# A change to a kernel

A Trainium2 kernel in raw Bass. Each change is traced through the code before it is run; then its result is given, and at the end why.

## The inputs

From the reference program:

~~~python
D_MODEL = 1024
BATCH = 1
SEQ = 256
DEPTH = 2
N_META = 16
D_CONV = 512
CONV_A_WIDTH = 3
DN_HEADS = 4
DN_HEAD_DIM = 128
DN_DIM = DN_HEADS * DN_HEAD_DIM
DN_CONV_WIDTH = 4
DN_CHUNK = 64
D_MIX = D_CONV + DN_DIM
IN_DIM = 3 * D_CONV + 4 * DN_DIM + 2 * DN_HEADS
SWA_HEADS = 16
SWA_KV_HEADS = 4
SWA_HEAD_DIM = 64
SWA_WINDOW = 128
SWA_BLOCK = 128
D_FF = 2816
FFN_CONV_WIDTH = 3
EPS = 1e-6
N_EVEN = (DEPTH + 1) // 2
N_ODD = DEPTH // 2
N_HEADS = 16
HEAD_DIM = D_MODEL // N_HEADS
D_FF_2 = 4 * D_MODEL
N_MIXERS = 2
N_A_LAYERS = (DEPTH + 1) // 2
N_B_LAYERS = DEPTH // 2
NUM_BUCKETS = 32
MAX_DISTANCE = 128
MOBA_BLOCK = 256
MOBA_TOPK = 3
MOBA_Q_CHUNK = 64
DSA_Q_LORA = 256
DSA_KV_LORA = 256
IDX_HEADS = 8
IDX_DIM = 64
DSA_TOPK_MAX = 256
DSA_Q_CHUNK = 128
DSA_IN_DIM = DSA_Q_LORA + DSA_KV_LORA + IDX_DIM + IDX_HEADS
NEG = -1e30
_drawn_inputs = setup_inputs
def setup_inputs(seed=0):
    out = dict(first_inputs(seed))
    for name, value in second_inputs(seed + 1).items():
        if name != "x":
            out[name + "_2"] = value
    return out
def setup_inputs(seed=0):
    import zlib
    import numpy as np
    out = dict(_drawn_inputs(seed))
    spreads = {}
    factors = {'swa_q_norm_w': 5.555,
     'swa_k_norm_w': 5.458,
     'swa_sinks': 8.0,
     'dsa_g_q_2': 3.002,
     'dsa_g_kv_2': 4.969}
    for name, (base, spread) in spreads.items():
        noise = np.random.default_rng([zlib.crc32(name.encode()), seed]).standard_normal(out[name].shape)
        drawn = base * np.exp(spread * noise) if base else spread * noise
        out[name] = __import__('jax').numpy.asarray(drawn.astype(out[name].dtype))
    for name, factor in factors.items():
        out[name] = (out[name] * factor).astype(out[name].dtype)
    return out
~~~

## The kernel

This version passes the check below. Parts that the changes do not touch are left out, as marked.

~~~python
from contextlib import ExitStack
import numpy as np
import concourse.bass as bass
from concourse import mybir
F32 = mybir.dt.float32
F32R = mybir.dt.float32r
ALU = mybir.AluOpType
ACT = mybir.ActivationFunctionType
AX_X = mybir.AxisListType.X
P = 128
D = 1024
KD = D // P
META = 16
SEQ = 256
T = META + SEQ
DFF = 2816
DFF2 = 4096
GATES = DFF // P
EPS = 1e-6
NEG = -1e30
GONE = -3e38
TOPK = 64
HEADS = 16
HD = 64
BUCKETS = 32
CH = ((0, META), (META, P), (META + P, P))
# ... lines 27 to 38 left out
RING = 4
BANKS = 4
AHEAD = 3
# ... lines 42 to 51 left out
    at, out = 0, {}
# ... lines 53 to 60 left out
        self.name, self.tiles, self.chunks = name, tiles, chunks
        self.per_tile, self.per_piece = per_tile, per_piece
        self.piece0, self.tile0 = piece0, tile0
# ... lines 64 to 67 left out
    for name, tiles, chunks, per_tile, per_piece in LINEARS:
# ... lines 69 to 72 left out
LIN, NPIECES = plan()
WIDTHS = [lin.width for lin in LIN.values() for _ in range(lin.pieces)]
IN_UP = 3
def build(nc, x_t, weights, params_d, consts_d, rel_scratch, out_t, last=None, dump=None):
    ctx = ExitStack()
    with ctx:
        sems = {}
        def S(name):
            if name not in sems:
                sems[name] = ctx.enter_context(nc.semaphore(name))
            return sems[name]
# ... lines 84 to 86 left out
        top, where = [0], {}
        def place(at, name, shape, dt=F32):
            n = 1
            for s in shape[1:]:
                n *= s
            assert at + n <= words, (name, at + n, words)
            return nc.alloc_sbuf_tensor_at(name, shape, dt, offset=base + 4 * at), at + (n + 7) // 8 * 8
# ... lines 94 to 102 left out
        x_at = top[0]
        x_hi = sb("x_hi", [P, KD, T], F32R)
        x_lo = sb("x_lo", [P, KD, T], F32R)
        y_hi = sb("y_hi", [P, KD, T], F32R)
        y_lo = sb("y_lo", [P, KD, T], F32R)
# ... lines 108 to 114 left out
        gb = sb("gb", [P, 2, IN_UP + T])
        cb = sb("cb", [P, 2, T])
        sg = sb("sg", [P, 2, T])
        vr = sb("vr", [P, 2, T])
        av = sb("av", [P, 2, T])
        small = sb("small", [P, 64])
        relv = sb("relv", [HEADS, VLEN])
        u_at = top[0]
        u_end = words
        a_hi, at = place(u_at, "a_hi", [P, GATES, T], F32R)
        a_lo, _ = place(at, "a_lo", [P, GATES, T], F32R)
        m_hi, at = place(u_at, "m_hi", [P, DFF2 // P, SEQ], F32R)
        m_lo, _ = place(at, "m_lo", [P, DFF2 // P, SEQ], F32R)
# ... lines 128 to 139 left out
        def prm_col(name, j=0, n=P):
            a = PARAM_AT[name][0] + j
            return prm[0:n, a:a + 1] if isinstance(a, int) else prm[0:n, bass.ds(a, 1)]
        bank = [ctx.enter_context(nc.psum_tensor(f"bank{i}", [P, 512], F32)) for i in range(8)]
        ident = C("ident")
# ... lines 145 to 149 left out
        evac_done = S("evac_done")
# ... lines 151 to 195 left out
        def act_round(act, g, i=0, step=RING):
            if g >= END_PIECE:
                return
            slot, turn = at_piece(g, i, step)
            act.wait_ge(landed[slot], 16 * (g // RING + 1) + i * (16 * step // RING))
            if g >= RING:
                act.wait_ge(piece_used, g - RING + 1 + i * step)
            nc.scalar.activation(w_hi[:, slot, 0:WIDTHS[g]], raw[:, slot, 0:WIDTHS[g]],
                                 ACT.Copy).then_inc(hi_ready, 1)
        def dve_rest(dve, g, i=0, step=RING):
            if g >= END_PIECE:
                return
            slot, _ = at_piece(g, i, step)
            dve.wait_ge(hi_ready, g + 1 + i * step)
            nc.vector.tensor_tensor(w_lo[:, slot, 0:WIDTHS[g]], raw[:, slot, 0:WIDTHS[g]],
                                    w_hi[:, slot, 0:WIDTHS[g]].bitcast(F32),
                                    ALU.subtract).then_inc(lo_ready, 1)
        def wait_tile(eng, lin, t, i=0, step=0):
# ... lines 214 to 219 stand in the diff
            out = tile_bank(lin, t)[:, 0:n]
            if lin.tile0 + t >= BANKS:
                pe.wait_ge(evac_done, lin.tile0 + t - BANKS + 1 + i * step)
            for q in range(lin.per_tile):
                g = lin.piece0 + t // lin.per_piece * lin.per_tile + q
                slot = g % RING
                pe.wait_ge(lo_ready, g + 1 + i * (step * lin.per_tile // lin.per_piece))
                k = lin.chunks // lin.per_tile
                for c in range(k):
                    w0 = (t % lin.per_piece * k + c) * P
                    whi, wlo = w_hi[:, slot, w0:w0 + P], w_lo[:, slot, w0:w0 + P]
                    chunk = q * k + c
                    if ready is not None:
                        ready(chunk)
                    xh, xl = inputs(lin.name, chunk)
                    end = chunk == lin.chunks - 1
                    nc.tensor.matmul(out, whi, xh, start=(chunk == 0), stop=False)
                    nc.tensor.matmul(out, whi, xl, start=False, stop=False)
                    mm = nc.tensor.matmul(out, wlo, xh, start=False, stop=end)
                if t % lin.per_piece == lin.per_piece - 1:
                    mm.then_inc(piece_used, 1)
        def norm_sum(pe, name):
            k = NORMS[name]
            a, n = (META, SEQ) if name in SECOND or name == "final" else (0, T)
# ... lines 244 to 251 stand in the diff
                elif name in A0:
                    pe.wait_ge(a_lo_ready, A0[name] + c + 1)
                elif name == "dsa_kv":
# ... lines 255 to 261 stand in the diff
                    nc.tensor.matmul(bank[7][0:HEADS, 0:VLEN],
                                     prm[0:BUCKETS, PARAM_AT["rel"][0]:PARAM_AT["rel"][0] + HEADS],
# ... lines 264 to 277 stand in the diff
            k = NORMS[name]
            n = SEQ if name in SECOND or name == "final" else T
            act.wait_ge(ms_done, k + 1)
            nc.scalar.activation(std[:, 0:n], bank[4][:, 0:n], ACT.Sqrt, bias=eps[:, 0:1],
                                 scale=1.0 / D).then_inc(std_done, 1)
# ... lines 283 to 291 left out
        def act_x_hi(act, name, c):
            nc.scalar.activation(x_hi[:, c, :], h[:, c, :], ACT.Copy,
                                 scale=norm_w(name, c)).then_inc(x_hi_ready, 1)
# ... lines 295 to 300 left out
        def pool_link(pool, ins):
            pool_count[0] += 1
            ins.then_inc(pool_own, 1)
            pool.wait_ge(pool_own, pool_count[0])
        def pool_squares(pool, c):
            if c == 0:
                ins = nc.gpsimd.tensor_tensor(acc[:], h[:, c, :], h[:, c, :], ALU.mult)
            else:
                pool_link(pool, nc.gpsimd.tensor_tensor(sq[:], h[:, c, :], h[:, c, :], ALU.mult))
                ins = nc.gpsimd.tensor_tensor(acc[:], acc[:], sq[:], ALU.add)
            if c == KD - 1:
                ins.then_inc(acc_done, 1)
# ... lines 313 to 315 left out
        def dve_link(dve, ins):
            dve_count[0] += 1
            ins.then_inc(dve_own, 1)
            dve.wait_ge(dve_own, dve_count[0])
        def act_link(act, ins):
            act_count[0] += 1
            ins.then_inc(act_own, 1)
# ... lines 323 to 363 left out
        def dve_gated(dve, name):
# ... lines 365 to 386 left out
            def slot_b(j, i):
# ... lines 388 to 394 left out
                nc.vector.tensor_tensor(vr[:, j % 2, :], tile_bank(lin, 2 * j + 1)[:, 0:T], rstd[:],
                                        ALU.mult).then_inc(evac_done, 1)
                dve.wait_ge(S("tap2_done"), p0 + j + 1 + 2 * i)
                nc.vector.scalar_tensor_tensor(out=cb[:, j % 2, :], in0=g[:, IN_UP - 2:IN_UP - 2 + T],
                                               scalar=conv_w(name, 0, j + 2 * i), in1=cb[:, j % 2, :],
                                               op0=ALU.mult, op1=ALU.add).then_inc(S("conv_done"), 1)
# ... lines 401 to 405 left out
        def act_gated(act, name):
# ... lines 407 to 409 left out
            def high(j, i):
                act.wait_ge(a_ready, p0 + j + 1 + 2 * i)
                nc.scalar.activation(a_hi[:, j + 2 * i, :], av[:, j % 2, :],
                                     ACT.Copy).then_inc(a_hi_ready, 1)
# ... lines 414 to 419 left out
            def slot_b(j, i):
                act_round(act, lin.piece0 + 2 * j + 1 + AHEAD, i, 4)
                act.wait_ge(evac_done, lin.tile0 + 2 * j + 1 + 4 * i)
                nc.scalar.activation(cb[:, j % 2, :], gb[:, j % 2, IN_UP:], ACT.Copy,
                                     scale=conv_w(name, 2, j + 2 * i)).then_inc(S("tap_done"), 1)
                if j:
                    high(j - 1, i)
            def silu(j, i):
                act.wait_ge(S("conv_done"), p0 + j + 1 + 2 * i)
                nc.scalar.activation(sg[:, j % 2, :], cb[:, j % 2, :],
                                     ACT.Silu).then_inc(S("silu_done"), 1)
# ... lines 431 to 433 left out
        (qkv, zs, expb, decb, betab, a_t, qk_t, dm, bt, bv, braw, ba, g1, g2, g3, l2s, l2r, colsb,
         ecol, negc, dlast, kdc, glast) = U([
            ("qkv", [P, 12, T]), ("zs", [P, 4, T]), ("expb", [P, 4, T]), ("decb", [P, 4, T]),
            ("betab", [P, 4, T]), ("a_t", [P, 3, 512]), ("qk_t", [P, 3, 512]), ("dm", [P, 3, 512]),
            ("bt", [P, 3, 512]), ("bv", [P, 3, 512]), ("braw", [36, T]), ("ba", [36, T]),
            ("g1", [36, T]), ("g2", [36, T]), ("g3", [36, T]), ("l2s", [8, T]), ("l2r", [8, T]),
            ("colsb", [P, 3, 36]), ("ecol", [P, 3, 4]), ("negc", [P, 3, 4]), ("dlast", [P, 3, 4]),
            ("kdc", [P, 3, 4]), ("glast", [P, 3, 4])], u_at)
# ... lines 442 to 455 stand in the diff
        A0_TILE = 17
        def mix_slots(eng, slot):
            for t in range(4):
                slot(t, 0)
            with eng.Fori(0, QKV // 4 - 1) as i:
                for t in range(4, 8):
# ... lines 462 to 469 stand in the diff
        p_done = [S(f"p_done{n}") for n in range(3)]
        p_ready = [S(f"p_ready{n}") for n in range(3)]
        y_done = [S(f"y_done{n}") for n in range(3)]
        xt_ready = [S(f"xt_ready{n}") for n in range(3)]
# ... lines 474 to 482 stand in the diff
                g = gb[:, t % 2, :]
                dve.wait_ge(S("mix_tap3"), t + 1 + 4 * i)
                for tap, done in ((2, S("mix_tap2")), (1, S("mix_tap1")), (0, S("mix_conv"))):
                    nc.vector.scalar_tensor_tensor(
                        out=cb[:, t % 2, :], in0=g[:, tap:tap + T], scalar=dn_w(tap, t + 4 * i),
                        in1=cb[:, t % 2, :], op0=ALU.mult, op1=ALU.add).then_inc(done, 1)
                    if tap:
                        dve.wait_ge(done, t + 1 + 4 * i)
            def slot(t, i):
# ... lines 492 to 497 left out
                nc.vector.tensor_tensor(gb[:, t % 2, IN_UP:], tile_bank(lin, t)[:, 0:T], rstd[:],
                                        ALU.mult).then_inc(evac_done, 1)
            def plain(t, dst, n=P):
# ... lines 501 to 506 stand in the diff
                                    ALU.add).then_inc(S("rel_ready"), 1)
# ... lines 508 to 515 stand in the diff
            dve_link(dve, nc.vector.tensor_tensor(g3[0:4, :], g3[0:4, :], g2[0:4, :], ALU.add))
            dve_link(dve, nc.vector.tensor_scalar(g3[0:4, :], g3[0:4, :], small[0:4, 0:1], -1.0,
                                                  ALU.mult, ALU.mult))
            dve.wait_ge(S("cleared"), 2)
            for t0, c in CH:
                nc.vector.tensor_tensor_scan(ba[0:4, t0:t0 + c], C("ones", 4)[:, 0:1].to_broadcast([4, c]),
                                             g3[0:4, t0:t0 + c], 0.0, ALU.mult,
# ... lines 523 to 561 stand in the diff
                for hd in range(4):
                    ins = nc.vector.tensor_scalar(dm[0:c, n, hd * c:(hd + 1) * c], decb[0:c, hd, t0:t0 + c],
                                                  colsb[0:c, n, hd:hd + 1], 0.0, ALU.subtract, ALU.min)
                ins.then_inc(S("diff_ready"), 1)
                nc.vector.tensor_copy(dlast[:, n, :], decb[:, :, t0 + c - 1]).then_inc(S("dlast_ready"), 1)
# ... lines 567 to 572 left out
            for f in range(8):
                dve.wait_ge(S("bc_done"), 8 + f + 1)
                if f == 0:
# ... lines 576 to 582 stand in the diff
                dve.wait_ge(S("gram_done"), 2 * n + 1)
                dve_link(dve, nc.vector.tensor_tensor(a_t[0:c, n, 0:w], bank[n][0:c, 0:w], dm[0:c, n, 0:w],
                                                      ALU.mult))
                a3 = a_t[0:c, n, 0:w].rearrange("p (h c) -> p h c", h=4)
                dve_link(dve, nc.vector.tensor_tensor(a3, a3, betab[0:c, :, t0:t0 + c], ALU.mult))
                nc.vector.tensor_tensor(a3, a3, C("strict", c)[:, 0:c].unsqueeze(1).to_broadcast([c, 4, c]),
                                        ALU.mult).then_inc(S("a_t_ready"), 1)
                dve.wait_ge(S("gram_done"), 2 * n + 2)
                dve_link(dve, nc.vector.tensor_tensor(qk_t[0:c, n, 0:w], bank[5 + n][0:c, 0:w],
                                                      dm[0:c, n, 0:w], ALU.mult))
# ... lines 593 to 613 stand in the diff
                if n:
                    dve.wait_ge(S("ks_done"), n)
                    for hd in range(4):
                        hs = slice(hd * P, (hd + 1) * P)
                        ins = nc.vector.scalar_tensor_tensor(
                            out=rr[0:c, hs], in0=bank[0][0:c, hs], scalar=negc[0:c, n, hd:hd + 1],
                            in1=bv[0:c, n, hs], op0=ALU.mult, op1=ALU.add)
                    ins.then_inc(S("r_ready"), 1)
                if n < 2:
                    dve.wait_ge(S("su_done"), n + 1)
# ... lines 624 to 634 stand in the diff
            dve.wait_ge(S("z_ready"), 4)
            for hd in range(4):
                nc.vector.scalar_tensor_tensor(out=zs[:, hd, :], in0=oT[:, hd, :], scalar=prm_col("dn_norm"),
                                               in1=zs[:, hd, :], op0=ALU.mult,
# ... lines 639 to 642 left out
            for hd in range(4):
                dve.wait_ge(S("on_bc"), hd + 1)
                nc.vector.tensor_tensor(zs[:, hd, :], zs[:, hd, :], bank[4 + hd][:, 0:T],
                                        ALU.mult).then_inc(S("y_ready"), 1)
            for hd in range(4):
                y_low(dve, "mix_out", 4 + hd, zs[:, hd, :])
        def y_low(dve, name, c, y, a=0, n=T):
            dve.wait_ge(y_hi_ready, Y0[name] + c + 1)
            nc.vector.tensor_tensor(y_lo[:, c, a:a + n], y, y_hi[:, c, a:a + n].bitcast(F32),
                                    ALU.subtract).then_inc(y_lo_ready, 1)
        def act_mix(act, name):
            lin = LIN[name]
            def silu(t, i):
                act.wait_ge(S("mix_conv"), t + 1 + 4 * i)
                nc.scalar.activation(qkv[:, t + 4 * i, :], cb[:, t % 2, :],
                                     ACT.Silu).then_inc(S("mix_silu"), 1)
# ... lines 659 to 666 left out
            def tap3(t, i):
                act.wait_ge(evac_done, lin.tile0 + t + 1 + 4 * i)
                if t > 1:
                    act.wait_ge(S("mix_silu"), t - 1 + 4 * i)
                nc.scalar.activation(cb[:, t % 2, :], gb[:, t % 2, IN_UP:], ACT.Copy,
                                     scale=dn_w(3, t + 4 * i)).then_inc(S("mix_tap3"), 1)
# ... lines 673 to 677 left out
            act.wait_ge(evac_done, lin.tile0 + BA + 1)
            act_link(act, nc.scalar.activation(g1[0:4, :], braw[0:4, :], ACT.Abs,
                                               bias=prm_col("dt_bias", 0, 4)))
            act_link(act, nc.scalar.activation(g1[0:4, :], g1[0:4, :], ACT.Exp, scale=-1.0))
# ... lines 682 to 711 stand in the diff
            nc.scalar.activation(glast[:], dlast[:], ACT.Exp).then_inc(S("exps_ready"), 1)
            act.wait_ge(S("dlast_ready"), 4)
            act_link(act, nc.scalar.activation(kdc[:], kdc[:], ACT.Exp))
            for n, (t0, c) in enumerate(CH):
# ... lines 716 to 741 stand in the diff
                act.wait_ge(S("ot_done"), n + 1)
                nc.scalar.activation(oT[:, :, t0:t0 + c], bank[2][:, 0:4 * c].rearrange(
                    "p (h c) -> p h c", h=4), ACT.Copy).then_inc(S("o_ready"), 1)
            act.wait_ge(S("on_sum"), 1)
            nc.scalar.activation(l2s[0:4, :], bank[5][0:4, 0:T], ACT.Sqrt, bias=eps[0:4, 0:1],
                                 scale=1.0 / P).then_inc(S("on_std"), 1)
            for hd in range(4):
                y_high(act, "mix_out", 4 + hd, zs[:, hd, :], 5 + hd)
        def p_of(n):
            return pb0[:, :] if n == 0 else pb[:, n - 1, :]
        def y_high(act, name, c, y, count, a=0, n=T):
            act.wait_ge(S("y_ready"), count)
            nc.scalar.activation(y_hi[:, c, a:a + n], y, ACT.Copy).then_inc(y_hi_ready, 1)
        def pool_mix(pool, name):
            nc.gpsimd.memset(ba[:], 0.0).then_inc(S("cleared"), 1)
            nc.gpsimd.memset(colsb[:], 0.0).then_inc(S("cleared"), 1)
            for f in range(8):
# ... lines 759 to 768 stand in the diff
            for level, n in INVERSE:
                t0, c = CH[n]
                w = 4 * c
                if level == 1:
                    pool.wait_ge(S("a_t_ready"), n + 1)
                elif level == 2:
                    pool.wait_ge(xt_ready[n], 1)
                else:
                    pool.wait_ge(p_done[n], level - 1)
                m = C("levels", c)[:, (level - 1) * P:(level - 1) * P + c]
# ... lines 779 to 788 stand in the diff
                                      start=(f == 0), stop=(f == 7))
            mm.then_inc(S("l2_sum"), 1)
            pe.wait_ge(S("rows_ready"), 4)
            for n, (t0, c) in enumerate(CH):
# ... lines 793 to 800 stand in the diff
                    pe.wait_ge(S("bc_read"), b - 8 + 1)
                    if b == 8:
# ... lines 803 to 811 stand in the diff
                    for hd in range(4):
                        k_ap = qkv[:, 4 + hd, t0:t0 + c]
# ... lines 814 to 827 stand in the diff
                for n in (1, 2, 0):
                    if level > LEVELS[n]:
                        continue
                    t0, c = CH[n]
                    pbank = INV_BANKS[n][0]
                    if level == 1:
# ... lines 834 to 840 stand in the diff
                            pe.wait_ge(p_ready[n], 1)
                        else:
# ... lines 843 to 851 stand in the diff
                    t0, c = CH[n]
                    pe.wait_ge(p_ready[n], level)
                    p = p_of(n)
# ... lines 855 to 863 stand in the diff
                if n:
                    pe.wait_ge(S("state_ready"), n)
                    for hd in range(4):
                        mm = nc.tensor.matmul(bank[0][0:c, hd * P:(hd + 1) * P], qkv[:, 4 + hd, t0:t0 + c],
                                              state[:, n - 1, hd, :], start=True, stop=True)
                    mm.then_inc(S("ks_done"), 1)
                    pe.wait_ge(S("r_ready"), n)
# ... lines 871 to 877 stand in the diff
                if n < 2:
                    if n == 0:
# ... lines 880 to 886 stand in the diff
                    pe.wait_ge(S("o_ready"), n)
                    pe.wait_ge(S("qd_ready"), 1)
                else:
                    pe.wait_ge(xt_ready[2], LEVELS[2])
                for hd in range(4):
# ... lines 892 to 895 left out
                    mm = nc.tensor.matmul(out, vn[0:c, hd * P:(hd + 1) * P],
                                          qk_t[0:c, n, hd * c:(hd + 1) * c], start=(n == 0), stop=True)
                mm.then_inc(S("ot_done"), 1)
            pe.wait_ge(S("osq_ready"), 1)
            for hd in range(4):
                mm = nc.tensor.matmul(bank[5][0:4, 0:T], C("head128")[:, 7 - hd:11 - hd],
                                      qkv[:, 8 + hd, :], start=(hd == 0), stop=(hd == 3))
            mm.then_inc(S("on_sum"), 1)
# ... lines 904 to 907 left out
        def store_rounds(eng, lin, slot, rounds_static=1):
# ... lines 909 to 911 left out
            rounds = lin.tiles // 4 - rounds_static
# ... lines 913 to 918 left out
        def dve_store(dve, name, dst, scaled=0):
            lin = LIN[name]
            n = cols(name)[1]
            def slot(t, i):
# ... lines 923 to 926 left out
                if t < scaled:
                    nc.vector.scalar_tensor_tensor(out=dst[:, t + 4 * i, :], in0=tile_bank(lin, t)[:, 0:n],
                                                   scalar=HD ** -0.5, in1=rstd[:, 0:n], op0=ALU.mult,
                                                   op1=ALU.mult).then_inc(evac_done, 1)
                else:
                    nc.vector.tensor_tensor(dst[:, t + 4 * i, :], tile_bank(lin, t)[:, 0:n],
                                            rstd[:, 0:n], ALU.mult).then_inc(evac_done, 1)
# ... lines 934 to 959 left out
        def att_pe(pe, at, before=None):
            s = at.s
            for step in range(HEADS + 3):
# ... lines 963 to 985 left out
                if 0 <= u < HEADS:
# ... lines 987 to 991 left out
                    off = META if at.sink else 0
# ... lines 993 to 997 left out
                    for cuts, base_, q0 in ((at.cuts_b, 3 * P if at.sink else 2 * P, off),
                                            (at.cuts_a, 0, off + P)):
                        for j, (c0, c, chunk) in enumerate(cuts):
                            mm = nc.tensor.matmul(ob[r, q0:q0 + P], at.v(u, chunk, c),
# ... lines 1002 to 1006 left out
        def att_dve(dve, at, rests=(), extra=None):
# ... lines 1008 to 1276 left out
        sqd, _ = place(u_at + 18 * SEQ, "sqd", [P, 4, SEQ])
        hs2, after = place(u_at + 18 * SEQ + 4 * SEQ, "hs2", [2, SEQ])
        hr2, _ = place(after, "hr2", [2, SEQ])
        rl, _ = place(u_at + 34 * SEQ + 2 * D + HEADS * 2 * P, "rl", [P, 2, 3 * P])
# ... lines 1281 to 1559 left out
    for level in range(7):
# ... lines 1561 to 1581 left out
    lin = LIN[name]
# ... lines 1583 to 1596 left out
    at = [sum(sizes[:i]) for i in range(len(sizes) + 1)]
# ... lines 1598 to 1629 left out
        at, n = PARAM_AT[name]
# ... lines 1631 to 1670 left out
~~~

## The check

Each version is built for the chip and then run in the instruction-level simulator with its race detector on. The run must end, and the outputs must be finite and agree with the reference within bounds. A version can fail by a data race, a semaphore race, a deadlock, NaN or inf, wrong values, a read of memory that it has not written, or a refusal by the build. The simulator fills memory that was never written with NaN and refuses most reads of bytes that still belong to an earlier tile.

## Change 1, to the kernel above

~~~diff
--- before.py
+++ after.py
@@ -214,6 +214,8 @@
             pieces = (t // lin.per_piece + 1) * lin.per_tile
             eng.wait_ge(piece_used, lin.piece0 + pieces + i * (step * lin.per_tile // lin.per_piece))
         def tile_bank(lin, t):
+            if lin is LIN["mix_in"] and t >= SIDE0:
+                return bank[BANKS - 1]
             return bank[(lin.tile0 + t) % BANKS]
         def pe_tile(pe, lin, t, i=0, step=0, ready=None):
             a, n = cols(lin.name)
@@ -244,8 +246,9 @@
             pe.wait_ge(acc_done, k + 1)
             nc.tensor.matmul(bank[4][:, 0:n], C("ones"), acc[:, a:a + n], start=True,
                              stop=True).then_inc(ms_done, 1)
-        def pe_linear(pe, name):
+        def pe_linear(pe, name, tiles=None):
             lin = LIN[name]
+            tiles = tiles or lin.tiles
             def ready(c):
                 if name in NORMS:
                     pe.wait_ge(x_lo_ready, 8 * NORMS[name] + c + 1)
@@ -255,7 +258,7 @@
                     pe.wait_ge(y_lo_ready, Y0["dsa_q"] + 2 + c + 1)
                 else:
                     pe.wait_ge(y_lo_ready, Y0[name] + c + 1)
-            for t in range(min(4, lin.tiles)):
+            for t in range(min(4, tiles)):
                 pe_tile(pe, lin, t, ready=ready if t == 0 else None)
                 if name == "mix_in" and t == 2:
                     pe.wait_ge(loaded, 16)
@@ -264,14 +267,14 @@
                                      C("onehot", BUCKETS), start=True, stop=True).then_inc(S("rel_done"), 1)
                 if t == (2 if name == "mix_in" else 0) and name in NORMS:
                     norm_sum(pe, name)
-            rounds = lin.tiles // 4 - 1
+            rounds = tiles // 4 - 1
             if lin.per_piece == 1 and rounds > 0:
                 with pe.Fori(0, rounds) as i:
                     for t in range(4):
                         pe_tile(pe, lin, 4 + t, i, 4)
-                rest = range(4 * (rounds + 1), lin.tiles)
+                rest = range(4 * (rounds + 1), tiles)
             else:
-                rest = range(4, lin.tiles)
+                rest = range(4, tiles)
             for t in rest:
                 pe_tile(pe, lin, t)
         def act_std(act, name):
@@ -442,14 +445,17 @@
         squares_at = u_at + 12 * T + 4 * 4 * T
         sqb, _ = place(squares_at, "sqb", [P, 8, T])
         kd, _ = place(squares_at + 2 * 3 * 512, "kd", [P, 3, 512])
-        oT, _ = place(u_at + 12 * T + 2 * 4 * T, "oT", [P, 4, T])
+        oT = place(where[y_hi.name] + 4 * T, "oT", [P, 4, T])[0]
         pb, _ = place(u_at + 12 * T + 3 * 4 * T, "pb", [P, 2, 512])
         state, _ = place(squares_at + 3 * 3 * 512, "state", [P, 2, 4, P])
-        xm, at = place(x_at, "xm", [P, 3, 512])
-        xt, at = place(at, "xt", [P, 3, 512])
-        rr, at = place(at, "rr", [P, 512])
+        xm, _ = place(u_at + 8 * T, "xm", [P, 2, 512])
+        xt, _ = place(u_at + 12 * T + 2 * 4 * T, "xt", [P, 2, 512])
+        rr, at = place(where[y_lo.name] + 4 * T, "rr", [P, 512])
         vn, _ = place(at, "vn", [P, 512])
-        pb0, _ = place(squares_at + 5 * 3 * 512 + 3 * T, "pb0", [META, 4 * META])
+        gates_at = squares_at + 5 * 3 * 512 + 2 * T
+        xm0, _ = place(gates_at, "xm0", [META, 4 * META])
+        pb0, _ = place(gates_at + T, "pb0", [META, 4 * META])
+        xt0, _ = place(gates_at + 2 * T, "xt0", [META, 4 * META])
         QKV = 12
         BA = 12
         Z0 = 13
@@ -462,8 +468,12 @@
                     slot(t, i)
         def dn_w(tap, f):
             return prm_col("dn_conv", tap * QKV + f)
-        INV_BANKS = {1: (bank[0], bank[5], bank[6]), 2: (bank[1], bank[7], bank[2]),
-                     0: (bank[3], bank[4], bank[4])}
+        INV_BANKS = {1: (bank[0][:, :], bank[5][:, :], bank[6][:, :]),
+                     2: (bank[1][:, :], bank[7][:, :], bank[2][:, :]),
+                     0: tuple(bank[4][:, 4 * META * i:4 * META * (i + 1)] for i in range(3))}
+        BC = (bank[0], bank[1], bank[2], bank[7])
+        SIDE0 = 13
+        SIDES = 16
         LEVELS = {0: 4, 1: 7, 2: 7}
         INVERSE = [(level, n) for level in range(1, 8) for n in (1, 2, 0) if level <= LEVELS[n]]
         bt_ready = [S(f"bt_ready{n}") for n in range(3)]
@@ -474,9 +484,11 @@
         def by_head(ap):
             return ap.rearrange("p (h c) -> p h c", h=4)
         def yt_bank(n):
-            c = CH[n][1]
-            off = 4 * c if n == 0 else 0
-            return INV_BANKS[n][2][:, off:off + 4 * c]
+            return INV_BANKS[n][2][:, 0:4 * CH[n][1]]
+        def xm_of(n):
+            return xm0[:, :] if n == 0 else xm[:, n - 1, :]
+        def xt_of(n):
+            return xt0[:, :] if n == 0 else xt[:, n - 1, :]
         def dve_mix(dve, name):
             lin = LIN[name]
             def conv(t, i):
@@ -501,6 +513,31 @@
                 wait_tile(dve, lin, t)
                 nc.vector.tensor_tensor(dst, tile_bank(lin, t)[0:n, 0:T], rstd[0:n, :],
                                         ALU.mult).then_inc(evac_done, 1)
+            def side(k):
+                t = SIDE0 + k
+                j, part = (k - 4) // 3, (k - 4) % 3
+                if k < 4:
+                    plain(t, zs[:, k, :])
+                else:
+                    plain(t, (vr[:, 0, :], vr[:, 1, :], sg[:, 0, :])[part])
+                dve_rest(dve, lin.piece0 + t + AHEAD)
+                if k < 4:
+                    return
+                if part == 1 and j:
+                    y_low(dve, "mix_out", j - 1, av[:, (j - 1) % 2, :])
+                if part == 2:
+                    dve.wait_ge(S("glu_tap"), j + 1)
+                    g = gb[:, j % 2, :]
+                    for tap in (1, 0):
+                        dve_link(dve, nc.vector.scalar_tensor_tensor(
+                            out=cb[:, j % 2, :], in0=g[:, 1 + tap:1 + tap + T],
+                            scalar=prm_col("conv_a", tap * 4 + j), in1=cb[:, j % 2, :],
+                            op0=ALU.mult, op1=ALU.add))
+                    dve.wait_ge(evac_done, lin.tile0 + t + 1)
+                    nc.vector.tensor_tensor(av[:, j % 2, :], cb[:, j % 2, :], sg[:, 0, :],
+                                            ALU.mult).then_inc(S("y_ready"), 1)
+                if k == SIDES - 1:
+                    y_low(dve, "mix_out", 3, av[:, 1, :])
             mix_slots(dve, slot)
             dve.wait_ge(S("rel_done"), 1)
             nc.vector.tensor_tensor(relv[:], bank[7][0:HEADS, 0:VLEN], C("future", HEADS),
@@ -508,8 +545,7 @@
             dve_rest(dve, lin.piece0 + BA + AHEAD)
             plain(BA, braw[:, :], 36)
             conv(QKV - 1, 0)
-            dve_rest(dve, lin.piece0 + Z0 + AHEAD)
-            plain(Z0, zs[:, 0, :])
+            side(0)
             dve.wait_ge(S("gates_act"), 1)
             dve_link(dve, nc.vector.tensor_scalar(g3[0:4, :], braw[0:4, :], prm_col("dt_bias", 0, 4), 0.0,
                                                   ALU.add, ALU.max))
@@ -523,39 +559,19 @@
                                              ALU.add).then_inc(S("rows_ready"), 1)
             dve_link(dve, nc.vector.tensor_scalar(g1[32:36, :], g1[32:36, :], 1.0, None, ALU.add))
             nc.vector.reciprocal(ba[32:36, :], g1[32:36, :]).then_inc(S("rows_ready"), 1)
-            for f in range(1, 4):
-                dve_rest(dve, lin.piece0 + Z0 + f + AHEAD)
-                plain(Z0 + f, zs[:, f, :])
-            for j in range(4):
-                t = A0_TILE + 3 * j
-                dve_rest(dve, lin.piece0 + t + AHEAD)
-                plain(t, vr[:, 0, :])
-                dve_rest(dve, lin.piece0 + t + 1 + AHEAD)
-                plain(t + 1, vr[:, 1, :])
-                if j:
-                    y_low(dve, "mix_out", j - 1, av[:, (j - 1) % 2, :])
-                dve_rest(dve, lin.piece0 + t + 2 + AHEAD)
-                plain(t + 2, sg[:, 0, :])
-                dve.wait_ge(S("glu_tap"), j + 1)
-                g = gb[:, j % 2, :]
-                for tap in (1, 0):
-                    dve_link(dve, nc.vector.scalar_tensor_tensor(
-                        out=cb[:, j % 2, :], in0=g[:, 1 + tap:1 + tap + T],
-                        scalar=prm_col("conv_a", tap * 4 + j), in1=cb[:, j % 2, :],
-                        op0=ALU.mult, op1=ALU.add))
-                dve.wait_ge(evac_done, lin.tile0 + t + 3)
-                nc.vector.tensor_tensor(av[:, j % 2, :], cb[:, j % 2, :], sg[:, 0, :],
-                                        ALU.mult).then_inc(S("y_ready"), 1)
-            y_low(dve, "mix_out", 3, av[:, 1, :])
+            for k in range(1, 4):
+                side(k)
             dve.wait_ge(S("cols_ps"), 1)
             nc.vector.tensor_copy(colsb[0:META, 0, :], bank[6][0:META, 0:36]).then_inc(S("cols_ready"), 1)
             nc.vector.tensor_copy(colsb[:, 1:3, :], bank[6][:, 36:108].rearrange(
                 "p (n k) -> p n k", n=2)).then_inc(S("cols_ready"), 1)
+            side(4)
             for hd in range(4):
                 dve.wait_ge(S("bc_done"), 4 + hd + 1)
-                nc.vector.tensor_copy(betab[:, hd, :], bank[hd][:, 0:T]).then_inc(S("bc_read"), 1)
+                nc.vector.tensor_copy(betab[:, hd, :], BC[hd][:, 0:T]).then_inc(S("bc_read"), 1)
             dve.wait_ge(S("l2_std"), 1)
             nc.vector.reciprocal(l2r[:], l2s[:]).then_inc(S("l2_ready"), 1)
+            side(5)
             dve.wait_ge(S("cols_ready"), 2)
             dve.wait_ge(S("decb_ready"), 4)
             for n, (t0, c) in enumerate(CH):
@@ -576,7 +592,8 @@
                     dve.wait_ge(S("mix_silu"), QKV)
                 nc.vector.scalar_tensor_tensor(
                     out=qkv[:, f, :], in0=qkv[:, f, :], scalar=P ** -0.5 if f < 4 else 1.0,
-                    in1=bank[f % 4][:, 0:T], op0=ALU.mult, op1=ALU.mult).then_inc(S("bc_read"), 1)
+                    in1=BC[f % 4][:, 0:T], op0=ALU.mult, op1=ALU.mult).then_inc(S("bc_read"), 1)
+            side(6)
             for n, (t0, c) in enumerate(CH):
                 w = 4 * c
                 dve.wait_ge(S("dm_ready"), n + 1)
@@ -593,21 +610,25 @@
                 q3 = qk_t[0:c, n, 0:w].rearrange("p (h c) -> p h c", h=4)
                 nc.vector.tensor_tensor(q3, q3, C("incl", c)[:, 0:c].unsqueeze(1).to_broadcast([c, 4, c]),
                                         ALU.mult).then_inc(S("qk_t_ready"), 1)
+            side(7)
             for level, n in INVERSE:
                 t0, c = CH[n]
                 w = 4 * c
+                if n == 1:
+                    side(7 + level)
                 if level == 1:
                     dve.wait_ge(bt_ready[n], 1)
-                    nc.vector.tensor_tensor(by_head(xt[0:c, n, 0:w]),
+                    nc.vector.tensor_tensor(by_head(xt_of(n)[0:c, 0:w]),
                                             ident[0:c, 0:c].unsqueeze(1).to_broadcast([c, 4, c]),
                                             by_head(bt[0:c, n, 0:w]), ALU.subtract).then_inc(xt_ready[n], 1)
                     continue
                 dve.wait_ge(y_done[n], level - 1)
                 if level < LEVELS[n]:
-                    nc.vector.tensor_tensor(xm[0:c, n, 0:w], xm[0:c, n, 0:w], INV_BANKS[n][1][0:c, 0:w],
+                    nc.vector.tensor_tensor(xm_of(n)[0:c, 0:w], xm_of(n)[0:c, 0:w], INV_BANKS[n][1][0:c, 0:w],
                                             ALU.subtract).then_inc(S("x_ready"), 1)
-                nc.vector.tensor_tensor(xt[0:c, n, 0:w], xt[0:c, n, 0:w], yt_bank(n)[0:c, :],
+                nc.vector.tensor_tensor(xt_of(n)[0:c, 0:w], xt_of(n)[0:c, 0:w], yt_bank(n)[0:c, :],
                                         ALU.subtract).then_inc(xt_ready[n], 1)
+            side(15)
             dve.wait_ge(S("rows_read"), 6)
             dve.wait_ge(S("negc_ready"), 1)
             for n, (t0, c) in enumerate(CH):
@@ -624,11 +645,11 @@
                     for hd in range(4):
                         hs = slice(hd * P, (hd + 1) * P)
                         if n == 0:
-                            ins = nc.vector.tensor_copy(state[:, 0, hd, :], bank[3][:, hs])
+                            ins = nc.vector.tensor_copy(state[:, 0, hd, :], bank[4][:, hs])
                         else:
                             ins = nc.vector.scalar_tensor_tensor(
                                 out=state[:, n, hd, :], in0=state[:, n - 1, hd, :], scalar=glast[:, n, hd:hd + 1],
-                                in1=bank[3][:, hs], op0=ALU.mult, op1=ALU.add)
+                                in1=bank[4][:, hs], op0=ALU.mult, op1=ALU.add)
                     ins.then_inc(S("state_ready"), 1)
                     dve.wait_ge(S("state_ready"), n + 1)
             dve.wait_ge(S("o_ready"), 3)
@@ -682,30 +703,34 @@
             nc.scalar.activation(g1[32:36, :], braw[32:36, :], ACT.Exp, scale=-1.0)
             nc.scalar.activation(small[0:4, 0:1], prm_col("a_log", 0, 4), ACT.Exp)
             nc.scalar.activation(g2[0:4, :], g1[0:4, :], ACT.Ln, bias=1.0).then_inc(S("gates_act"), 1)
-            for f in range(4):
-                act_round(act, lin.piece0 + Z0 + f + AHEAD)
-                act.wait_ge(evac_done, lin.tile0 + Z0 + f + 1)
-                nc.scalar.activation(zs[:, f, :], zs[:, f, :], ACT.Silu).then_inc(S("z_ready"), 1)
-            for j in range(4):
-                t = A0_TILE + 3 * j
+            def side(k):
+                t = SIDE0 + k
+                j, part = (k - 4) // 3, (k - 4) % 3
                 act_round(act, lin.piece0 + t + AHEAD)
-                if j:
+                if k < 4:
+                    act.wait_ge(evac_done, lin.tile0 + t + 1)
+                    nc.scalar.activation(zs[:, k, :], zs[:, k, :], ACT.Silu).then_inc(S("z_ready"), 1)
+                elif part == 0 and j:
                     y_high(act, "mix_out", j - 1, av[:, (j - 1) % 2, :], j)
-                act_round(act, lin.piece0 + t + 1 + AHEAD)
-                act_round(act, lin.piece0 + t + 2 + AHEAD)
-                act.wait_ge(S("glu_ready"), j + 1)
-                nc.scalar.activation(cb[:, j % 2, :], gb[:, j % 2, IN_UP:], ACT.Copy,
-                                     scale=prm_col("conv_a", 8 + j)).then_inc(S("glu_tap"), 1)
-            y_high(act, "mix_out", 3, av[:, 1, :], 4)
+                elif part == 2:
+                    act.wait_ge(S("glu_ready"), j + 1)
+                    nc.scalar.activation(cb[:, j % 2, :], gb[:, j % 2, IN_UP:], ACT.Copy,
+                                         scale=prm_col("conv_a", 8 + j)).then_inc(S("glu_tap"), 1)
+                if k == SIDES - 1:
+                    y_high(act, "mix_out", 3, av[:, 1, :], 4)
+            for k in range(4):
+                side(k)
             act.wait_ge(S("l2_sum"), 1)
             nc.scalar.activation(l2s[:], bank[5][0:8, 0:T], ACT.Sqrt, bias=eps[0:8, 0:1],
                                  scale=1.0).then_inc(S("l2_std"), 1)
+            side(4)
             for hd in range(4):
                 act.wait_ge(S("bc_done"), hd + 1)
-                nc.scalar.activation(decb[:, hd, :], bank[hd][:, 0:T], ACT.Copy).then_inc(
+                nc.scalar.activation(decb[:, hd, :], BC[hd][:, 0:T], ACT.Copy).then_inc(
                     S("decb_ready"), 1)
-                nc.scalar.activation(expb[:, hd, :], bank[hd][:, 0:T], ACT.Exp).then_inc(
+                nc.scalar.activation(expb[:, hd, :], BC[hd][:, 0:T], ACT.Exp).then_inc(
                     S("expb_ready"), 1)
+            side(5)
             act.wait_ge(S("cols_ready"), 2)
             nc.scalar.activation(ecol[:], colsb[:, :, 0:4], ACT.Exp).then_inc(S("exps_ready"), 1)
             act.wait_ge(S("dlast_ready"), 3)
@@ -716,26 +741,31 @@
                 act.wait_ge(S("diff_ready"), n + 1)
                 nc.scalar.activation(dm[0:c, n, 0:4 * c], dm[0:c, n, 0:4 * c],
                                      ACT.Exp).then_inc(S("dm_ready"), 1)
+            side(6)
             act.wait_ge(S("qk_t_ready"), 3)
+            side(7)
             for n, (t0, c) in enumerate(CH):
                 act.wait_ge(S("rows_done"), 2 * n + 1)
                 for hd in range(4):
                     hs = slice(hd * P, (hd + 1) * P)
-                    ins = nc.scalar.activation(kd[0:c, n, hs], bank[3][0:c, hs], ACT.Copy,
+                    ins = nc.scalar.activation(kd[0:c, n, hs], bank[4][0:c, hs], ACT.Copy,
                                                scale=kdc[0:c, n, hd:hd + 1])
                 ins.then_inc(S("rows_read"), 1)
                 act.wait_ge(S("rows_done"), 2 * n + 2)
                 for hd in range(4):
                     hs = slice(hd * P, (hd + 1) * P)
-                    ins = nc.scalar.activation(bv[0:c, n, hs], bank[4][0:c, hs], ACT.Copy,
+                    ins = nc.scalar.activation(bv[0:c, n, hs], bank[0][0:c, hs], ACT.Copy,
                                                scale=colsb[0:c, n, 32 + hd:33 + hd])
                 ins.then_inc(S("rows_read"), 1)
             for level, n in INVERSE:
                 t0, c = CH[n]
                 w = 4 * c
                 act.wait_ge(p_done[n], level)
-                dst = xm[0:c, n, 0:w] if level == 1 else p_of(n)[0:c, 0:w]
+                dst = xm_of(n)[0:c, 0:w] if level == 1 else p_of(n)[0:c, 0:w]
                 nc.scalar.activation(dst, INV_BANKS[n][0][0:c, 0:w], ACT.Copy).then_inc(p_ready[n], 1)
+                if n == (0 if level <= LEVELS[0] else 2):
+                    side(7 + level)
+            side(15)
             for n, (t0, c) in enumerate(CH):
                 act.wait_ge(S("vn_done"), n + 1)
                 nc.scalar.activation(vn[0:c, :], bank[1][0:c, :], ACT.Copy).then_inc(S("vn_ready"), 1)
@@ -759,10 +789,11 @@
                 pool.wait_ge(S("mix_silu"), f + 1)
                 nc.gpsimd.tensor_tensor(sqb[:, f, :], qkv[:, f, :], qkv[:, f, :],
                                         ALU.mult).then_inc(S("sqk_ready"), 1)
-            for j in range(4):
+            def glu(j):
                 pool.wait_ge(evac_done, LIN[name].tile0 + A0_TILE + 3 * j + 2)
                 nc.gpsimd.tensor_tensor(gb[:, j % 2, IN_UP:], vr[:, 0, :], vr[:, 1, :],
                                         ALU.mult).then_inc(S("glu_ready"), 1)
+            glu(0)
             pool.wait_ge(S("bc_read"), 8)
             pool.wait_ge(S("expb_ready"), 4)
             nc.gpsimd.tensor_tensor(expb[:], qkv[:, 0:4, :], expb[:], ALU.mult).then_inc(S("qd_ready"), 1)
@@ -779,10 +810,18 @@
                 nc.gpsimd.tensor_tensor(by_head(bt[0:c, n, 0:w]), by_head(a_t[0:c, n, 0:w]),
                                         m.unsqueeze(1).to_broadcast([c, 4, c]),
                                         ALU.mult).then_inc(bt_ready[n], 1)
+                if (level, n) in ((2, 0), (5, 2), (7, 2)):
+                    glu(1 + (2, 5, 7).index(level))
             pool.wait_ge(S("o_ready"), 3)
             nc.gpsimd.tensor_tensor(qkv[:, 8:12, :], oT[:], oT[:], ALU.mult).then_inc(S("osq_ready"), 1)
         def pe_mix(pe, name):
-            pe_linear(pe, name)
+            lin = LIN[name]
+            pe_linear(pe, name, SIDE0)
+            def side(k):
+                pe.wait_ge(evac_done, lin.tile0 + SIDE0 + k)
+                pe_tile(pe, lin, SIDE0 + k)
+            for k in range(4):
+                side(k)
             for f in range(8):
                 pe.wait_ge(S("sqk_ready"), f + 1)
                 mm = nc.tensor.matmul(bank[5][0:8, 0:T], C("head128")[:, 7 - f:15 - f], sqb[:, f, :],
@@ -793,8 +832,10 @@
                 tr = nc.tensor.transpose(bank[6][0:c, n * 36:(n + 1) * 36], ba[0:36, t0:t0 + c],
                                          ident[0:36, 0:36])
             tr.then_inc(S("cols_ps"), 1)
-            pe.wait_ge(evac_done, LIN[name].tile0 + LIN[name].tiles)
+            side(4)
             for b in range(16):
+                if b == 8:
+                    side(5)
                 if 4 <= b < 8:
                     pe.wait_ge(S("expb_ready"), b - 4 + 1)
                 if b >= 8:
@@ -803,9 +844,10 @@
                         pe.wait_ge(S("l2_ready"), 1)
                 rows = 36 if b < 8 else 8
                 col = (b, 32 + b - 4, b - 8)[min(b // 4, 2)]
-                nc.tensor.matmul(bank[b % 4][:, 0:T], ident[0:rows, col:col + 1].to_broadcast([rows, P]),
+                nc.tensor.matmul(BC[b % 4][:, 0:T], ident[0:rows, col:col + 1].to_broadcast([rows, P]),
                                  (ba if b < 8 else l2r)[0:rows, :], start=True,
                                  stop=True).then_inc(S("bc_done"), 1)
+            side(6)
             pe.wait_ge(S("bc_read"), 12)
             for n, (t0, c) in enumerate(CH):
                 for x, bk in ((4, bank[n]), (0, bank[5 + n])):
@@ -814,14 +856,17 @@
                         mm = nc.tensor.matmul(bk[0:c, hd * c:(hd + 1) * c], k_ap,
                                               qkv[:, x + hd, t0:t0 + c], start=True, stop=True)
                     mm.then_inc(S("gram_done"), 1)
+            side(7)
+            pe.wait_ge(S("a_t_ready"), 1)
             for n, (t0, c) in enumerate(CH):
-                for x, bk in ((4, bank[3]), (8, bank[4])):
+                for x, bk in ((4, bank[4]), (8, bank[0])):
                     if n:
                         pe.wait_ge(S("rows_read"), 2 * n - (1 if x == 4 else 0))
                     for hd in range(4):
                         tr = nc.tensor.transpose(bk[0:c, hd * P:(hd + 1) * P], qkv[:, x + hd, t0:t0 + c],
                                                  ident)
                     tr.then_inc(S("rows_done"), 1)
+            side(8)
             pe.wait_ge(S("qk_t_ready"), 3)
             pe.wait_ge(S("rows_read"), 6)
             for level in range(1, 8):
@@ -834,7 +879,7 @@
                         pe.wait_ge(xt_ready[n], 1)
                         for hd in range(4):
                             hs = slice(hd * c, (hd + 1) * c)
-                            mm = nc.tensor.transpose(pbank[0:c, hs], xt[0:c, n, hs], ident[0:c, 0:c])
+                            mm = nc.tensor.transpose(pbank[0:c, hs], xt_of(n)[0:c, hs], ident[0:c, 0:c])
                     else:
                         pe.wait_ge(bt_ready[n], level)
                         if level == 2:
@@ -843,9 +888,10 @@
                             pe.wait_ge(xt_ready[n], level - 1)
                         for hd in range(4):
                             hs = slice(hd * c, (hd + 1) * c)
-                            mm = nc.tensor.matmul(pbank[0:c, hs], bt[0:c, n, hs], xm[0:c, n, hs],
+                            mm = nc.tensor.matmul(pbank[0:c, hs], bt[0:c, n, hs], xm_of(n)[0:c, hs],
                                                   start=True, stop=True)
                     mm.then_inc(p_done[n], 1)
+                side(8 + level)
                 for n in (1, 2, 0):
                     if level == 1 or level > LEVELS[n]:
                         continue
@@ -855,9 +901,9 @@
                     for hd in range(4):
                         hs = slice(hd * c, (hd + 1) * c)
                         if level < LEVELS[n]:
-                            nc.tensor.matmul(INV_BANKS[n][1][0:c, hs], xt[0:c, n, hs], p[0:c, hs],
+                            nc.tensor.matmul(INV_BANKS[n][1][0:c, hs], xt_of(n)[0:c, hs], p[0:c, hs],
                                              start=True, stop=True)
-                        mm = nc.tensor.matmul(yt_bank(n)[0:c, hs], p[0:c, hs], xt[0:c, n, hs],
+                        mm = nc.tensor.matmul(yt_bank(n)[0:c, hs], p[0:c, hs], xt_of(n)[0:c, hs],
                                               start=True, stop=True)
                     mm.then_inc(y_done[n], 1)
             for n, (t0, c) in enumerate(CH):
@@ -871,7 +917,7 @@
                 pe.wait_ge(xt_ready[n], LEVELS[n])
                 for hd in range(4):
                     hs = slice(hd * P, (hd + 1) * P)
-                    mm = nc.tensor.matmul(bank[1][0:c, hs], xt[0:c, n, hd * c:(hd + 1) * c],
+                    mm = nc.tensor.matmul(bank[1][0:c, hs], xt_of(n)[0:c, hd * c:(hd + 1) * c],
                                           rr[0:c, hs] if n else bv[0:c, n, hs], start=True, stop=True)
                 mm.then_inc(S("vn_done"), 1)
                 pe.wait_ge(S("vn_ready"), n + 1)
@@ -880,7 +926,7 @@
                         pe.wait_ge(p_ready[0], LEVELS[0])
                     for hd in range(4):
                         hs = slice(hd * P, (hd + 1) * P)
-                        mm = nc.tensor.matmul(bank[3][:, hs], kd[0:c, n, hs], vn[0:c, hs],
+                        mm = nc.tensor.matmul(bank[4][:, hs], kd[0:c, n, hs], vn[0:c, hs],
                                               start=True, stop=True)
                     mm.then_inc(S("su_done"), 1)
                 if n:
~~~

### Trace

1. The hunks in order:
- `tile_bank`: mix_in tiles with t >= 13 all use bank[3].
- `pe_linear` takes a `tiles` limit, so rounds and rest follow it.
- Placement: oT moves to y_hi + 4T; rr and vn to y_lo + 4T; xm to u_at + 8T; xt to u_at + 20T; xm0, pb0 and xt0 into the g1, g2 and g3 areas.
- `INV_BANKS`: chunk 0 uses three 64-word slices of bank[4]. `BC` = banks 0, 1, 2, 7. SIDE0 = 13, SIDES = 16.
- `yt_bank`, `xm_of`, `xt_of`: helpers for these.
- `dve_mix`: `side(k)` replaces the Z and A0 loops, with calls spread through the later work; state reads bank[4].
- `act_mix`: its own `side(k)`, spread likewise; kd reads bank[4], bv reads bank[0].
- `pool_mix`: `glu(j)`, with 0 early and 1 to 3 inside the inverse loop.
- `pe_mix`: 13 plain tiles, then 16 sides spread out; rows use banks 4 and 0, after a new wait on a_t_ready; the state update uses bank[4].

2. Bank 3. PE `side(k)` waits `evac_done` at tile0+13+k, so the previous tile has been read before the next is written. At k=0 that covers all 13 main tiles, which also frees banks 0, 1 and 2 for BC. Bank 7 held the rel product. DVE reads it into relv before producing the `rows_ready` counts, and PE waits for `rows_ready` 4 before any BC matmul. No conflict appears here.

3. Banks 4 and 0. Is bank[0] still holding chunk 0's gram when the v transposes write it? `pe.wait_ge(S("a_t_ready"), 1)` follows DVE's read of bank[0], so that closes. For chunk 0's inverse in bank 4, PE starts y after `p_ready`, which follows ACT's copy. The next p waits on `xt_ready[n]` at level-1, after DVE's reads. The three slices are therefore used in turn, not concurrently.

4. Memory.
- With qkv at u_at, u_at+8T is qkv[8:12], the v rows. ACT writes xm after `p_done` level 1, which follows all row transposes on PE.
- xt covers decb. 2*512 = 1024 words fit in 4T = 1088. The printed decb readers are DVE instructions ahead of the inverse.
- rr plus vn take 1024 of the 1088 words in y_lo[4:8]. oT takes y_hi[4:8], rewritten only after the `on_sum` chain.
- xm0, pb0 and xt0 need 64 words each, within areas of T = 272.

The lines filling `where` are left out, so that lookup is not judged.

5. Weight pieces. DVE `side(k)` runs `plain(t, ...)`, then `dve_rest(dve, lin.piece0 + t + AHEAD)` with t = 13+k and AHEAD = 3, so it splits relative piece 16+k. Its first instruction is `dve.wait_ge(hi_ready, g + 1 + i * step)`. The matching increment is in ACT's `act_round(act, lin.piece0 + t + AHEAD)`, the first call of ACT's `side(k)`. Each ACT round adds one to `hi_ready`, in piece order. Hence DVE side k cannot finish before ACT side k has issued its round. The BA slot's `dve_rest` covers piece 15, so sides 0 to 2 have their weights.

6. Sides 0 to 5. Sides 0 to 3 run together on all three engines. ACT side 4 follows l2_std, which needs PE's l2 sum only. DVE side 4 follows colsb. PE side 4 follows the column transposes, needing DVE's earlier `rows_ready`. ACT side 5 comes after its reads of the four BC banks, whose matmuls PE issues after side 4. PE side 5 is placed at b == 8 before the wait on `l2_ready`, and DVE produces `l2_ready` before its side 5. These sides move forward.

7. Sides 6 and 7. ACT side 6 follows dm, which needs DVE's diff loop, ahead of DVE side 6. Its `glu_ready` 1 comes from Pool's glu(0), gated by k=5's evacuation. DVE's taps then get `glu_tap` 1. ACT then waits `qk_t_ready` 3, which DVE reaches before its side 7. PE side 7 follows gram. ACT side 7 issues relative piece 23, so `hi_ready` can reach piece0+24. No cycle so far.

8. Side 8, at the first trip of INVERSE, (level, n) = (1, 1). On DVE:
`if n == 1: side(7 + level)`
comes before the level-1 branch, so side(8) runs before the subtraction that ends `.then_inc(xt_ready[n], 1)`. Within side(8), t = 21. `plain` completes from PE's side(8), which sits before PE's inverse waits. Next comes `dve_rest` on relative piece 24, needing `hi_ready` at piece0+25.

9. Who supplies that count? ACT's loop is:
`act.wait_ge(p_done[n], level)`
the copy into `xm_of(n)` or `p_of(n)`, and then `if n == (0 if level <= LEVELS[0] else 2): side(7 + level)`. At level 1 the order of n is 1, 2, 0 and LEVELS[0] = 4, so ACT's side(8) follows the copies for all three chunks. ACT's first wait is `p_done[1]` >= 1.

10. Who supplies `p_done[1]`? PE at level 1 runs `pe.wait_ge(xt_ready[n], 1)` and transposes `xt_of(n)` before `mm.then_inc(p_done[n], 1)`. The only printed increment that makes `xt_ready[1]` 1 is DVE's level-1 subtraction, behind DVE's side(8). The ring is:
- DVE waits `hi_ready` piece0+25 from ACT side(8).
- ACT waits `p_done[1]` 1 from PE level 1.
- PE waits `xt_ready[1]` 1 from DVE, after its side(8).

11. Could an earlier round have issued piece 24? ACT's sides issue 16 at side 0 and 23 at side 7, one each. `act_round` is skipped only when g >= END_PIECE, and DVE's `dve_rest` has the same exit. Tile 24 is one of the 29 mix_in tiles (13 + 16) and its weights are needed, so the exit does not apply. A surplus round earlier would give some piece two `hi_ready` increments, contrary to the count g+1 that DVE uses. Pool cannot break the ring: level 1 `bt` needs only `a_t_ready`, and level 2 waits on `xt_ready[n]`.

12. Remaining sides, for comparison. At level 2, DVE side(9) waits on ACT side(9), which needs level-2 `p_done`. That depends on `bt_ready` 2 and level-1 xt, already produced before DVE side(9), so that step would not form the same ring. Level 1 differs because its p is a transpose of xt from that very level.

13. Weighing. The bank and memory moves examined close on semaphores. The ring at side(8) depends on no timing: each of the three engines runs its stream in order and reaches its wait on every schedule. The forecast is that mix_in runs through side 7, then DVE, ACT and PE stop at level 1 of the inverse, with Pool next waiting on `xt_ready`. No output is produced.

Verdict before the run: it deadlocks (chance of passing: 3 in 100).

### Result

The version deadlocked.

~~~text
DeadlockException: Deadlock detected!
simulate(): machine quiescent with 53 timeline(s) still parked — deadlock:
  core 0 I-1178: parked on SemWait { wait: SyncWait { sync_type: semaphore, id: 133, ant_name: Some("p_done1"), wait_mode: sem_ge_imm, wait_value: Some(1), wait_reg: None }, receive_overhead_ns: 8 }
  core 0 I-13116: parked on SemWait { wait: SyncWait { sync_type: semaphore, id: 142, ant_name: Some("xt_ready1"), wait_mode: sem_ge_imm, wait_value: Some(1), wait_reg: None }, receive_overhead_ns: 35 }
[cut]
~~~

## Trying a fix

Steps 8 to 10 found this ring. `p_done1` at 1 is ACT's level-1 wait; `xt_ready1` at 1 fits PE, or Pool at level 2. The message is cut before any `hi_ready` line. DVE's `side(8)` must follow all three level-1 subtractions.

~~~diff
--- before.py
+++ after.py
@@ -615,5 +615,5 @@
                 t0, c = CH[n]
                 w = 4 * c
-                if n == 1:
+                if n == 1 and level > 1:
                     side(7 + level)
                 if level == 1:
@@ -622,4 +622,6 @@
                                             ident[0:c, 0:c].unsqueeze(1).to_broadcast([c, 4, c]),
                                             by_head(bt[0:c, n, 0:w]), ALU.subtract).then_inc(xt_ready[n], 1)
+                    if n == 0:
+                        side(7 + level)
                     continue
                 dve.wait_ge(y_done[n], level - 1)
~~~

Chunk 0 ends level 1, so `xt_ready` reaches 1 for all chunks before DVE's `side(8)`. PE can transpose, ACT can copy and issue piece 24, and DVE proceeds. Sides 9 to 15 keep their order, and their waits point to earlier work. Every side still runs once. The main risk is a race or misplaced buffer hidden behind the deadlock, especially in the relocated `rr`, `vn`, `oT` or bank reuse, where some lines are left out. Chance of passing: 82 in 100.

The patched version passed the check.

The run confirms that moving DVE's `side(8)` behind the n = 0 subtraction cures the deadlock; the patched version was not run on a chip. All sides stay interleaved; only `side(8)` loses its place ahead of the level-1 subtractions. "DVE's `side(8)` must follow all three level-1 subtractions" holds only while ACT's `side(8)` stays after its three copies: calling that one before ACT's level-1 `p_done` waits is another place to mend.

## Why change 1 failed

The deciding rule is in the code: on one engine, a wait must not precede the increment that the wait's producer needs. Before the change, PE, DVE and ACT finished all mix_in tiles ahead of the inverse, so no weight round stood between `xt_ready` and `p_done`. A chip would hang too: the Trainium skill's page on debugging hangs names unsatisfiable semaphore waits as a cause (not run).

The trace in hindsight. Steps 8 to 10 decided it, and both results bear them out.

Steps 5 and 11 rested on left-out lines: one piece per mix_in tile, and END_PIECE lying beyond piece 24. The results agree with both. Step 12 is loose in one point: `bt_ready` 2 is Pool's increment and may come after DVE reaches `side(9)`; what stands earlier in DVE's stream is the `xt_ready` that Pool waits for, so its conclusion stands. The patched version keeps the bank and memory moves of steps 2 to 4 and the level-2 order of step 12, so the simulator's check raised nothing against them.

To carry over. When work with cross-engine waits is interleaved into another engine-to-engine loop, check at the first trip of each engine whether the inserted call stands before an increment that its producer's matching call depends on.
